# A change to a kernel

A Trainium2 kernel in Tile. Each change is traced through the code before it is run; then its result is given, and at the end why.

## The inputs

From the reference program:

~~~python
D_MODEL = 1024
BATCH = 1
SEQ = 512
DEPTH = 2
CTX_LEN = 256
GRID_W = 64
SGU_HEADS = 4
SGU_HEAD_DIM = 64
SGU_W = SGU_HEADS * SGU_HEAD_DIM
CHUNK = 128
FNET_GROUPS = 4
FNET_GROUP_DIM = 64
FNET_W = FNET_GROUPS * FNET_GROUP_DIM
MLA_HEADS = 4
QK_NOPE_DIM = 128
QK_ROPE_DIM = 64
QK_DIM = QK_NOPE_DIM + QK_ROPE_DIM
V_DIM = 128
Q_LORA = 256
KV_LORA = 128
MLA_W = MLA_HEADS * V_DIM
Q_BLOCK = 128
ROPE_THETA = 10000.0
OFF_U = 0
OFF_V = OFF_U + SGU_W
OFF_F = OFF_V + SGU_W
OFF_Q = OFF_F + FNET_W
OFF_KV = OFF_Q + Q_LORA
OFF_KR = OFF_KV + KV_LORA
IN_W = OFF_KR + QK_ROPE_DIM
MIX_W = SGU_W + FNET_W + MLA_W
N_EXPERTS = 16
EC_FACTOR = 2
D_EXPERT = 512
EPS = 1e-6
kernel_name = "hybrid_dit_sgu_fnet_mla_ecmoe"
_drawn_inputs = setup_inputs
def setup_inputs(seed: int = 0) -> dict:
    key = jax.random.key(seed)
    ks = jax.random.split(key, 22)
    def nrm(k, shape, scale):
        return jax.random.normal(k, shape, jnp.float32) * scale
    return {
        "x": nrm(ks[0], (BATCH, SEQ, D_MODEL), 1.0),
        "c": nrm(ks[1], (BATCH, D_MODEL), 1.0),
        "ctx": nrm(ks[2], (BATCH, CTX_LEN, D_MODEL), 1.0),
        "c_ctx": nrm(ks[3], (D_MODEL,), 1.0),
        "w_ada": nrm(ks[4], (DEPTH, D_MODEL, 6 * D_MODEL), 0.5 * D_MODEL ** -0.5),
        "b_ada": nrm(ks[5], (DEPTH, 6 * D_MODEL), 0.01),
        "w_in": nrm(ks[6], (DEPTH, D_MODEL, IN_W), D_MODEL ** -0.5),
        "sgu_norm": 1.0 + nrm(ks[7], (DEPTH, SGU_W), 0.01),
        "w_sgu": nrm(ks[8], (DEPTH, SGU_HEADS, CHUNK, CHUNK), CHUNK ** -0.5),
        "b_sgu": 1.0 + nrm(ks[9], (DEPTH, SGU_HEADS, CHUNK), 0.01),
        "q_lora_norm": 1.0 + nrm(ks[10], (DEPTH, Q_LORA), 0.01),
        "w_uq": nrm(ks[11], (DEPTH, Q_LORA, MLA_HEADS * QK_DIM), Q_LORA ** -0.5),
        "kv_lora_norm": 1.0 + nrm(ks[12], (DEPTH, KV_LORA), 0.01),
        "w_ukv": nrm(ks[13], (DEPTH, KV_LORA, MLA_HEADS * (QK_NOPE_DIM + V_DIM)), KV_LORA ** -0.5),
        "q_norm": 1.0 + nrm(ks[14], (DEPTH, QK_DIM), 0.01),
        "k_norm": 1.0 + nrm(ks[15], (DEPTH, QK_DIM), 0.01),
        "w_out": nrm(ks[16], (DEPTH, MIX_W, D_MODEL), MIX_W ** -0.5),
        "w_router": nrm(ks[17], (DEPTH, D_MODEL, N_EXPERTS), D_MODEL ** -0.5),
        "w_gate": nrm(ks[18], (DEPTH, N_EXPERTS, D_MODEL, D_EXPERT), D_MODEL ** -0.5),
        "w_up": nrm(ks[19], (DEPTH, N_EXPERTS, D_MODEL, D_EXPERT), D_MODEL ** -0.5),
        "w_down": nrm(ks[20], (DEPTH, N_EXPERTS, D_EXPERT, D_MODEL), D_EXPERT ** -0.5),
    }
def setup_inputs(seed=0):
    import zlib
    import numpy as np
    out = dict(_drawn_inputs(seed))
    spreads = {}
    factors = {'ctx': 4.679,
     'b_ada': 4.495,
     'sgu_norm': 8.0,
     'b_sgu': 8.0,
     'q_lora_norm': 8.0,
     'kv_lora_norm': 8.0,
     'q_norm': 8.0,
     'k_norm': 8.0}
    for name, (base, spread) in spreads.items():
        noise = np.random.default_rng([zlib.crc32(name.encode()), seed]).standard_normal(out[name].shape)
        drawn = base * np.exp(spread * noise) if base else spread * noise
        out[name] = __import__('jax').numpy.asarray(drawn.astype(out[name].dtype))
    for name, factor in factors.items():
        out[name] = (out[name] * factor).astype(out[name].dtype)
    return out
~~~

## The kernel

This version passes the check below. Parts that the changes do not touch are left out, as marked.

~~~python
import math
from contextlib import ExitStack
import numpy as np
import concourse.bass as bass
import concourse.tile as tile
from concourse import mybir
from concourse.masks import make_identity
from concourse._compat import with_exitstack
F32 = mybir.dt.float32
F32R = mybir.dt.float32r
BF16 = mybir.dt.bfloat16
I32 = mybir.dt.int32
U32 = mybir.dt.uint32
AF = mybir.ActivationFunctionType
OP = mybir.AluOpType
AX = mybir.AxisListType
# ... lines 17 to 25 left out
NT2 = 7
FG2 = (3, 7)
FH = 1
PG = lambda l, p, a: p
AW = lambda l, p, a: a
A1 = lambda l, p, a: a if l else p
RP = {"W2": PG, "W3": AW, "four": AW, "Wuq": AW, "Wo": PG}
OV1 = 4
# ... lines 34 to 40 stand in the diff
FK = 2
@with_exitstack
def tile_hybrid_dit(ctx: ExitStack, tc: tile.TileContext, I: dict, out: bass.AP, mark=lambda s: None):
    nc = tc.nc
    D = 1024
    LT, CT = 4, 2
    NE = 16
    act, dve, pool, pe = nc.scalar, nc.vector, nc.gpsimd, nc.tensor
    cst = ctx.enter_context(tc.tile_pool(name="cst", bufs=1))
    pgp = ctx.enter_context(tc.tile_pool(name="pgp", bufs=NPG))
    wk = ctx.enter_context(tc.tile_pool(name="wk", bufs=2))
    st = ctx.enter_context(tc.tile_pool(name="st", bufs=4))
    ps = ctx.enter_context(tc.tile_pool(name="ps", bufs=1, space=PSUM))
    dr = ctx.enter_context(tc.tile_pool(name="dr", bufs=1, space=DRAM))
    uid = [0]
    def nm(s):
        uid[0] += 1
        return f"{s}{uid[0]}"
    def page(dt=F32):
        return pgp.tile([128, PGW], dt, tag="pg", name=nm("pg"), bufs=NPG)
    def awp(dt=F32):
        return pgp.tile([128, PGW], dt, tag="aw", name=nm("aw"), bufs=NAW)
    def psA():
        return ps.tile([128, 1024], F32, tag="A", name=nm("A"), bufs=2)
    def psB():
        return ps.tile([128, 512], F32, tag="B", name=nm("B"), bufs=4)
    def t4(dt=F32):
        return wk.tile([128, 1024], dt, tag="t4", name=nm("t4"), bufs=NT4)
# ... lines 69 to 75 stand in the diff
        return ap.bitcast(F32)
    def copy(o, i, **k):
        act.activation(o, i, AF.Copy, **k)
    def sub(eng, lo, full, hi):
        eng.tensor_tensor(lo, full, f(hi), op=OP.subtract)
# ... lines 81 to 88 stand in the diff
        mm(o, a[1], b[0], False, last)
    def rms(o, ss, n):
        pool.tensor_scalar(o, ss, 1.0 / n, EPS, op0=OP.mult, op1=OP.add)
        e = mhalf[:, :o.shape[-1]]
        if len(o.shape) == 3:
            e = mhalf[:, :1].unsqueeze(1).to_broadcast(list(o.shape))
        pool.tensor_tensor(o, o, e, op=OP.pow)
    def sumsq(acc, src):
        j = t2(BF16) if src.shape[-1] <= 512 else wk.tile([128, 1024], BF16, tag="t2", name=nm("t2"), bufs=NT2)
        act.activation(j[:, :src.shape[-1]], src, AF.Square, accum_out=acc)
# ... lines 99 to 108 left out
    dve.tensor_tensor(sel, ident[:, 0:16], ident[:, 32:48], op=OP.add)
    dve.tensor_tensor(sel, sel, ident[:, 64:80], op=OP.add)
    dve.tensor_tensor(sel, sel, ident[:, 96:112], op=OP.add)
    ccol = cst.tile([128, 2, 8], F32, name="ccol")
    ld(ccol[:, 0, :], I["c"].rearrange("o (p j) -> p (o j)", j=8))
    ld(ccol[:, 1, :], I["c_ctx"].rearrange("(p j) -> p j", j=8))
    cT = cst.tile([128, 8, 32], F32, name="cT")
    pool.memset(cT, 0.0)
    act.activation(cT[:, :, 0:2].rearrange("p j s -> p s j"), ccol, AF.Silu)
    cols = {}
    rows = {}
    mod1 = {}
    mod2 = {}
    adps = {}
    def ada_load(l, hf, u, w):
        v = I["w_ada"][l].rearrange("(p j) n -> p j n", j=8)[:, 2 * u:2 * u + 2]
        for c in range(2):
# ... lines 126 to 139 stand in the diff
            mod1[l] = cst.tile([128, 2, 32], F32, tag="mod1", name=f"mod1_{l}", bufs=2)
            mod2[l] = cst.tile([128, 2, 16], F32, tag="mod2", name=f"mod2_{l}", bufs=2)
        m = mod1[l]
        a = t2()
        copy(a[:, 0:256], p[:, 0:256])
        t = psB()
        for x in range(2):
            pe.transpose(t[:, x * 128:(x + 1) * 128], a[:, x * 128:(x + 1) * 128], ident)
        tv = t[:, 0:256].rearrange("p (b c r w) -> p b c r w", b=2, c=2, r=2)
        def part(v, c):
            return v.rearrange("p (c h r b) -> p c h b r", c=2, h=2, r=2)[:, c, hf]
        for s in range(2):
            for c in range(2):
                dve.tensor_tensor(part(m[:, s, 0:16], c), tv[:, :, c, :, s], part(cols[l][:, 7:23], c), op=OP.add)
        dve.tensor_scalar(m[:, :, 8 + 4 * hf:12 + 4 * hf], m[:, :, 8 + 4 * hf:12 + 4 * hf], 1.0, None, op0=OP.add)
    def ada_unit(l, g, j):
        if j == 0:
            adps[l, g] = psB()
        p = adps[l, g]
        w = awp()
        ld(w[:, 0:2048], I["w_ada"][l].rearrange("(p j) n -> p j n", j=8)[:, j, g * 2048:(g + 1) * 2048])
        for q in range(4):
            mm(p[32 * q:32 * q + 32, :], cT[:, j, :], w[:, q * 512:(q + 1) * 512], j == 0, j == 7)
# ... lines 163 to 165 left out
    def ada_finish(l, g):
        p = adps[l, g]
        a = t2()
        copy(a, p)
        m = mod1[l]
        t = psB()
# ... lines 172 to 176 left out
        for s in range(2):
            dve.tensor_tensor(m[:, s, o:o + 8].rearrange("p (j q) -> p q j", j=2), tv[:, :, js[0]:js[1], s], bv,
                              op=OP.add)
        m = mod2[l]
        for kh in range(2):
            t = psB()
            for k in range(4):
                for h in range(2):
                    mm(t[64 * h:64 * h + 64, k * 128:(k + 1) * 128], a[:, 4 * kh + k::8], ident, True, True)
            tv = t.rearrange("p (k j w) -> p k j w", k=4, j=4)
            for h in range(2):
                o = (0 if g == 1 else 8) + 4 * kh
                dst = m[64 * h:64 * h + 64, :, o:o + 4]
                j = (2 if g == 1 else 0) + h
                bv = cols[l][64 * h:64 * h + 64, 55 + 8 * (g - 1) + 4 * kh:59 + 8 * (g - 1) + 4 * kh]
                dve.tensor_tensor(dst.rearrange("p s k -> p k s"), tv[64 * h:64 * h + 64, :, j, 0:2],
                                  bv.unsqueeze(2).to_broadcast([64, 4, 2]), op=OP.add)
        if g == 2:
            dve.tensor_scalar(m[:, :, 8:16], m[:, :, 8:16], 1.0, None, op0=OP.add)
    def gate_b(g, l, which, s):
        for h in range(2):
            p = psB()
            for k in range(4):
                c = 16 + 8 * (which - 1) + 4 * h + k
                pe.transpose(p[:, k * 128:(k + 1) * 128], mod1[l][:, s, c:c + 1].to_broadcast([128, 128]), ident)
            if h:
                dve.tensor_copy(g[:, 512:1024], p)
            else:
                copy(g[:, 0:512], p)
# ... lines 206 to 214 left out
    def after(a, b):
        tc.add_manual_dep(a.ins, b.ins.name, mybir.DependencyInfo(mybir.DependencyClass.Sync,
                                                                  mybir.DependencyReason.DATA), reason="order")
# ... lines 218 to 224 left out
    def fill(n):
        for _ in range(min(n, len(queue))):
            mark("+ada")
            queue.pop(0)()
            mark("-ada")
# ... lines 230 to 238 left out
    def load_rows(l, r, kn):
        def src(o, n):
            return bass.AP(tensor=I["rowp"].tensor, offset=I["rowp"].offset + l * 640 + o, ap=[[0, 128], [1, n]])
        ld(r, src(0, 512))
        ld(kn, src(512, 128))
        rows[l] = r
    def load_w(src, c0, n, scale=None, later=None, rp=page):
        K = src.shape[0] // 128
        kk = max(1, 2048 // n)
        W = []
        v = src.rearrange("(k p) n -> p k n", p=128)
        for i, k0 in enumerate(range(0, K, kk)):
            m = min(kk, K - k0)
            raw, hi, lo = rp(), page(F32R), page(F32R)
            rv = raw[:, 0:m * n].rearrange("p (k n) -> p k n", k=m)
            hm = m if later is None else m // 2
            for j in range(0, m, hm):
                ld(rv[:, j:j + hm], v[:, k0 + j:k0 + j + hm, c0:c0 + n])
            def fin(i=i, k0=k0, m=m, hi=hi, lo=lo, raw=raw, rv=rv):
                if scale is not None:
                    for j in range(m):
                        dve.tensor_scalar(rv[:, j], rv[:, j], scale[:, k0 + j:k0 + j + 1], None, op0=OP.mult)
                copy(hi[:, 0:m * n], raw[:, 0:m * n])
                sub(pool if i % 2 else dve, lo[:, 0:m * n], raw[:, 0:m * n], hi[:, 0:m * n])
            def part(j, eng, m=m, hi=hi, lo=lo, raw=raw):
                c = slice(j * n, (j + m // 2) * n)
                copy(hi[:, c], raw[:, c])
                sub(eng, lo[:, c], raw[:, c], hi[:, c])
            if later is None:
                fin()
            else:
                later.append(lambda p=part: p(0, dve))
                later.append(lambda p=part, m=m: p(m // 2, pool))
            for j in range(m):
                W.append((hi[:, j * n:(j + 1) * n], lo[:, j * n:(j + 1) * n]))
        return W
    def proj_k(o, H, L, a, W, k, K):
        mm3(o, (H[k][:, a * 128:(a + 1) * 128], L[k][:, a * 128:(a + 1) * 128]), W[k], k == 0, k == K - 1)
    def proj(o, H, L, a, W, fl=()):
        for k in range(len(W)):
            proj_k(o, H, L, a, W, k, len(W))
            if k in fl:
                fill(1)
    def steps(n, *stages):
        S = len(stages)
        def one(i):
            for z in range(S):
                if 0 <= i - z < n:
                    stages[z](i - z)
        return [lambda i=i: one(i) for i in range(n + S - 1)]
# ... lines 289 to 293 left out
        for _, i, j in todo:
            chains[i][j]()
    def rope(tab, src, a, dst, nh):
# ... lines 297 to 305 left out
        dve.tensor_tensor(dst, src, cs.unsqueeze(1).to_broadcast([128, nh, 64]), op=OP.mult)
        dve.tensor_tensor(dst, dst, b[:, 0:64 * nh].rearrange("p (h e) -> p h e", h=nh), op=OP.add)
    def layer(l):
        last = l == 1
        win = I["w_in"][l]
# ... lines 311 to 313 left out
        mark("ln1")
        def ln1_load(s):
            n = CT if s else LT
            src = (c_d if s else x_d) if l == 0 else (xc_d if s else None)
            pgs = [page()[:, 0:2048].rearrange("p (a d) -> p a d", a=2) for _ in range(n // 2)]
            for a in range(n):
                if src is not None:
                    ld(pgs[a // 2][:, a % 2], src[a * 128:(a + 1) * 128, :])
            return pgs
        def ln1(s, pgs):
            n = CT if s else LT
            ss, r = small(4), small(4)
            for a in range(n):
                xa = xi = pgs[a // 2][:, a % 2]
                if l and s == 0:
                    xi = xres[a // 2][:, a % 2]
                sumsq(ss[:, a:a + 1], xi)
                rms(r[:, a:a + 1], ss[:, a:a + 1], D)
                dve.tensor_scalar(xa, xi, r[:, a:a + 1], None, op0=OP.mult)
        w1f = []
        if l == 0:
            load_cols(0)
            xl = ln1_load(0)
            wa = [ada_load(0, 0, u, page()) for u in range(4)]
            W1 = load_w(win, 768, 448, later=w1f)
            wb = [ada_load(0, 1, u, page()) for u in range(4)]
            xcx = ln1_load(1)
            ln1(0, xl)
            mark("+ada")
            for u in range(4):
                ada_half(0, 0, u, wa[u])
            mark("-ada")
            load_cols(1)
        else:
            W1 = load_w(win, 768, 448)
            xl, xcx = ln1_load(0), ln1_load(1)
            ln1(0, xl)
            ln1(1, xcx)
        mark("ht")
        HS = {}
        raws = {}
        pgl, pgc = page(), page()
        rope_t = pgc[:, 1024:1536].rearrange("p (c a d) -> p c a d", c=2, a=4)
        krs = pgc[:, 1536:1920].rearrange("p (i e) -> p i e", i=6)
        def ht_step(s, pgs, hi, lo, i):
            n = CT if s else LT
            w = n * 128
            g = 4 // n
            m = mod1[l]
            t = psB()
            for z in range(g):
                k = i * g + z
                for a in range(n):
                    pe.transpose(t[:, z * w + a * 128:z * w + (a + 1) * 128],
                                 pgs[a // 2][:, a % 2, k * 128:(k + 1) * 128], ident)
            for z in range(g):
                k = i * g + z
                kk = 2048 // w
                o = (k % kk) * w
                h_, l_ = hi[k // kk][:, o:o + w], lo[k // kk][:, o:o + w]
                src = t[:, z * w:(z + 1) * w]
                act.activation(h_, src, AF.Identity, scale=m[:, s, 8 + k:9 + k], bias=m[:, s, k:k + 1])
                u = t2()
                dve.tensor_scalar(u[:, :w], src, m[:, s, 8 + k:9 + k], m[:, s, k:k + 1], op0=OP.mult, op1=OP.add)
                sub(pool if k % 2 else dve, l_, u[:, :w], h_)
# ... lines 379 to 470 stand in the diff
            i = 2 * j
            act.activation(upv[:, i:i + 2], tv[:, :, 0:256], AF.Gelu_apprx_tanh)
            act.activation(vv, tv[:, :, 256:512], AF.Gelu_apprx_tanh)
            for z in range(2):
                sumsq(sv[:, i + z:i + z + 1], vv[:, z])
            rms(rv[:, i:i + 2], sv[:, i:i + 2], 256)
            for z in range(2):
# ... lines 478 to 483 stand in the diff
        flv = flo[:, 0:1536].rearrange("p (i e) -> p i e", i=6)
        for j in range(npair):
            s, a0 = (0, 2 * j) if j < 2 else (1, 0)
            t = psB()
            for z in range(2):
                proj(t[:, z * 256:(z + 1) * 256], HS[s][0], HS[s][1], a0 + z, W3)
                fill(FG3)
            i = 2 * j
            split(t.rearrange("p (z e) -> p z e", z=2), fhv[:, i:i + 2], flv[:, i:i + 2])
        mark("cT")
        rq, rkv = small(8), small(8)
        cTp = {}
        kvpg = page(F32R)
        for s in (0, 1):
            n = CT if s else LT
            w = n * 128
            q_too = not (last and s)
# ... lines 501 to 503 left out
            for a in range(n):
                i = a + 4 * s
                d = raws[s, a]
                if q_too:
                    dve.tensor_scalar(d[:, 0:256], d[:, 0:256], rq[:, i:i + 1], None, op0=OP.mult)
                dve.tensor_scalar(d[:, 256:384], d[:, 256:384], rkv[:, i:i + 1], None, op0=OP.mult)
            def tpose(ft, hi, lo):
                t = psB()
                for a in range(n):
                    pe.transpose(t[:, a * 128:(a + 1) * 128], raws[s, a][:, ft * 128:(ft + 1) * 128], ident)
                split(t[:, 0:w], hi, lo)
                cTp[s, ft] = (hi, lo)
            if q_too:
                qpg = page(F32R)
# ... lines 518 to 521 left out
        after(dve.tensor_tensor(rows[l][:, 256:384], rows[l][:, 256:384], pgc[:, 1920:2048], op=OP.mult), g1_end)
        raw = krs[:, 0:6]
        pool.tensor_tensor(raw, raw, rows[l][:, 448:512].unsqueeze(1).to_broadcast([128, 6, 64]), op=OP.mult)
        kb = t2()[:, 0:256].rearrange("p (a c z i) -> p a c z i", a=4, c=2, z=2)
        kv5 = krs[:, 0:4].rearrange("p a (c z i) -> p a c z i", c=2, z=2)
        sn5 = rope_t[:, 1].rearrange("p a (c z i) -> p a c z i", c=2, z=2)
        for z in range(2):
            for c in range(2):
                pool.tensor_tensor(kb[:, :, c, z], kv5[:, :, c, 1 - z], sn5[:, :, c, z], op=OP.mult)
        dve.tensor_tensor(krs[:, 0:4], krs[:, 0:4], rope_t[:, 0], op=OP.mult)
        dve.tensor_tensor(kv5, kv5, kb, op=OP.add)
# ... lines 533 to 536 left out
        def ypages(s, k0, k1):
            n = CT if s else LT
            w = n * 128
            per = 1024 // w
            for k in range(k0, k1):
                if (k - k0) % per == 0:
                    p = page(F32R)
                o = ((k - k0) % per) * 2 * w
                yT[s, k] = (p[:, o:o + w], p[:, o + w:o + 2 * w])
        mark("sgu")
        ni = 4 if last else 6
        wsr = t2()
# ... lines 549 to 614 left out
        for s in streams:
            def mk(s=s):
# ... lines 617 to 671 left out
        def q_post(i):
# ... lines 673 to 680 left out
            dst = qr[:, 0:256] if s == 0 else q[:, 512:768]
# ... lines 682 to 783 left out
        def att_p(n):
            s, h, a = units[n]
            t = aS[n]
            W = 256 if s else 768
# ... lines 788 to 865 left out
        WT = {}
# ... lines 867 to 874 left out
        def wout_stages(s):
            n = CT if s else LT
            w = n * 128
            src = c_d if s else x_d
            C = WT[s] = dict(ss=small(8), r=small(4))
            g = g1p[:, s * 1024:(s + 1) * 1024]
            ys = ([yT[s, k][0] for k in range(8)], [yT[s, k][1] for k in range(8)])
            C["aff"] = t2()
            if l == 0 and s == 0:
                for z in range(2):
                    xres[z] = page()[:, 0:2048].rearrange("p (a d) -> p a d", a=2)
                for a in range(LT):
                    ld(xres[a // 2][:, a % 2], src[a * 128:(a + 1) * 128, :])
            if s:
                xc = page()[:, 0:2048].rearrange("p (a d) -> p a d", a=2)
                for a in range(n):
                    ld(xc[:, a], src[a * 128:(a + 1) * 128, :])
            for a in range(n):
                C["x", a] = xc[:, a] if s else xres[a // 2][:, a % 2]
            def w_mm(a, h):
                t = C["t", a, h] = psA()[:, 0:512]
                proj(t, ys[0], ys[1], a, Wo[h])
            def w_add(a, h):
                xt, t = C["x", a], C["t", a, h]
                hs = slice(h * 512, (h + 1) * 512)
                u = t2()
                dve.tensor_tensor(u, t, g[:, hs], op=OP.mult)
                dve.tensor_tensor(xt[:, hs], xt[:, hs], u, op=OP.add)
                act.activation(t2()[:, 0:512], xt[:, hs], AF.Square, scale=1.0 / 32,
                               accum_out=C["ss"][:, 2 * a + h:2 * a + h + 1])
            def w_post(a):
# ... lines 906 to 911 left out
                pool.tensor_scalar(r, ss[:, 0:1], ss[:, 1:2], EPS, op0=OP.add, op1=OP.add)
                pool.tensor_tensor(r, r, mhalf[:, 0:1], op=OP.pow)
                dve.tensor_scalar(u, xt, r, None, op0=OP.mult)
                pool.dma_start(xr_d[s][a * 128:(a + 1) * 128, :], u)
            def w_t(a):
                t = [psB(), psB()]
# ... lines 918 to 921 left out
            def w_r(a):
                hT = C["h", a]
                t = psB()
                for k in range(8):
                    mm(t[32 * (k % 4):32 * (k % 4) + 32, 384:512], wr[:, k, :], hT[:, k * 128:(k + 1) * 128],
                       k < 4, k >= 4)
                lgs = t2()[:, 0:128]
                copy(lgs, t[:, 384:512])
                lg = t[:, 0:16]
                mm(lg, lgs, sel, True, True)
                mx, sm, af = small(1), small(1), small(16)
                dve.reduce_max(mx, lg, axis=AX.X)
                dve.tensor_scalar(mx, mx, -1.0, None, op0=OP.mult)
                act.activation(af, lg, AF.Exp, bias=mx, accum_out=sm)
                dve.reciprocal(sm, sm)
                dve.tensor_scalar(af, af, sm, None, op0=OP.mult)
                pe.transpose(t[0:16, 128:256], af, ident)
# ... lines 939 to 964 stand in the diff
            gc = cst.tile([128, 16], F32, tag=f"gc{s}", name=nm("gc"), bufs=1)
            for o in (0, 16):
                dve.tensor_copy(gc[0:64, o // 2:o // 2 + 8], t[0:64, o:o + 16:2])
                dve.tensor_copy(gc[64:128, o // 2:o // 2 + 8], t[64:128, o + 1:o + 16:2])
            ig = cst.tile([64, 16], I32, tag=f"ig{s}", name=nm("ig"), bufs=1)
            dve.tensor_copy(ig, t[0:64, 16:32])
            sc = ig
            if s:
                sc = cst.tile([64, 16], I32, tag="isc", name=nm("isc"), bufs=1)
                dve.tensor_scalar(sc, t[0:64, 16:32], 2.0, hcol, op0=OP.mult, op1=OP.add)
            R[s] = (gc, ig, sc)
        Wt = {}
        M = {}
        def wpages(names, p, kt):
            kk = kt // 2
            n = 2048 // kk
            for z in range(2):
                for name, i in ((name, i) for name in names for i in range(2)):
                    g = awp() if (kt == 4 and z == 1) else page()
                    wload(g[:, 0:2048], I[name][l, 2 * p + i].rearrange("(p k) n -> p (k n)", k=kt)
# ... lines 985 to 987 left out
        def loads_gu(p):
            if p < 8:
                mark("moe")
                wpages(("w_gate", "w_up"), p, 8)
        def loads_d(p):
            if p < 8:
                mark("moe")
                wpages(("w_down",), p, 4)
        xc2 = xc_d.rearrange("n (h d) -> (n h) d", h=2)
        def prep(s, p):
            ig = R[s][1]
            xg = t4()
            if s == 0:
                for i in range(2):
                    e = 2 * p + i
                    pool.indirect_dma_start(out=xg[64 * i:64 * i + 64], out_offset=None, in_=xr_d[0],
                                            in_offset=bass.IndirectOffsetOnAxis(ap=ig[:, e:e + 1], axis=0))
            else:
                for i in range(4):
                    e = 2 * p + i
                    pool.indirect_dma_start(out=xg[32 * i:32 * i + 32], out_offset=None, in_=xr_d[1],
                                            in_offset=bass.IndirectOffsetOnAxis(ap=ig[0:32, e:e + 1], axis=0))
            M["xg", s, p] = xg
        def prep_t(s, p):
            xg = M["xg", s, p]
            t = [psB(), psB()]
# ... lines 1014 to 1020 left out
        def gu(s, p):
            xs = M["xs", s, p]
            if s == 0:
                t = psA()
                for z, name in enumerate(("w_gate", "w_up")):
                    for k in range(8):
                        for i in range(2):
                            mm(t[64 * i:64 * i + 64, z * 512:(z + 1) * 512],
                               xs[:, k * 128 + 64 * i:k * 128 + 64 * i + 64], Wt[name, p, i, k], k == 0, k == 7)
                hd = t2()
                act.activation(hd, t[:, 0:512], AF.Silu)
                dve.tensor_tensor(hd, hd, t[:, 512:1024], op=OP.mult)
            else:
                t = psB()
                for k in range(8):
                    for q in range(4):
                        i = q % 2
                        b = k * 128 + 64 * (p % 2) + 32 * i
                        mm(t[32 * q:32 * q + 32], xs[:, b:b + 32], Wt["w_up" if q >= 2 else "w_gate", p, i, k],
                           k == 0, k == 7)
                hd = t2()
                act.activation(hd[64:128], t[0:64], AF.Silu)
                dve.tensor_tensor(hd[64:128], hd[64:128], t[64:128], op=OP.mult)
            M["hd", s, p] = hd
        def th_(s, p):
            hd = M["hd", s, p]
            t = psB()
            r = slice(64, 128) if s else slice(0, 128)
            w = 64 if s else 128
            for k in range(4):
                pe.transpose(t[:, k * w:(k + 1) * w], hd[r, k::4], ident[r, r])
            hT = t2()
            copy(hT[:, 0:4 * w], t[:, 0:4 * w])
            M["hT", s, p] = hT
        def dn(s, p):
            hT = M["hT", s, p]
            gc, ig, sc = R[s]
            t = psB() if s else psA()
            if s == 0:
                for k in range(4):
                    for h in range(2):
                        for i in range(2):
                            mm(t[64 * i:64 * i + 64, h * 512:(h + 1) * 512],
                               hT[:, k * 128 + 64 * i:k * 128 + 64 * i + 64],
                               Wt["w_down", p, i, k][:, h * 512:(h + 1) * 512], k == 0, k == 3)
                yh, yl = t4(F32R), t4(F32R)
                for h in range(2):
                    hs = slice(h * 512, (h + 1) * 512)
                    dve.scalar_tensor_tensor(t[:, hs], t[:, hs], gc[:, p:p + 1], gb[:, hs], op0=OP.mult, op1=OP.mult)
                copy(yh, t)
                sub(dve, yl, t, yh)
                oh = t2(F32R)
                dve.tensor_scalar(oh, iota, gc[:, 8 + p:9 + p], None, op0=OP.is_equal)
                M["y", p] = (yh, yl, oh)
                return
            for k in range(4):
                for q in range(4):
                    i, h = q // 2, q % 2
                    mm(t[32 * q:32 * q + 32, 0:512], hT[:, k * 64 + 32 * i:k * 64 + 32 * i + 32],
                       Wt["w_down", p, i, k][:, h * 512:(h + 1) * 512], k == 0, k == 3)
            y = t2()
            dve.scalar_tensor_tensor(y, t[:, 0:512], gc[:, p:p + 1], gh, op0=OP.mult, op1=OP.mult)
            for i in range(2):
                e = 2 * p + i
                pool.indirect_dma_start(out=xc2, out_offset=bass.IndirectOffsetOnAxis(ap=sc[:, e:e + 1], axis=0),
                                        in_=y[64 * i:64 * i + 64], in_offset=None, compute_op=OP.add)
        def scat(p):
            yh, yl, oh = M["y", p]
            for a in range(LT):
                xa = xres[a // 2][:, a % 2]
                for h in range(2):
                    hs = slice(h * 512, (h + 1) * 512)
                    t = psB()
                    o1 = oh[:, a * 128:(a + 1) * 128]
                    mm(t, o1, yh[:, hs], True, False)
                    mm(t, o1, yl[:, hs], False, True)
                    dve.tensor_tensor(xa[:, hs], xa[:, hs], t, op=OP.add)
                if last and p == 7:
                    ld(out_d[a * 128:(a + 1) * 128, :], xa)
        if not last:
            mark("wout1")
            n1, m1, d1, p1, q1, r1 = wout_stages(1)
            mark("wout0")
            n0, m0, d0, p0, q0, r0 = wout_stages(0)
            T = [(m1, d1, a) for a in range(n1)] + [(m0, d0, a) for a in range(n0)]
            skew(len(T), lambda i: T[i][0](T[i][2], 0), lambda i: T[i][1](T[i][2], 0))
            mark("wout1")
            skew(n1, lambda a: m1(a, 1), p1, q1)
            mark("wout0")
            m0(0, 1)
            for a in range(n1):
                r1(a)
            router_a(1)
# ... lines 1114 to 1128 stand in the diff
            mark("wout0")
            n0, m0, d0, p0, q0, r0 = wout_stages(0)
            skew(n0, lambda a: m0(a, 0), lambda a: d0(a, 0))
            skew(n0, lambda a: m0(a, 1), p0, q0, r0)
            loads_gu(0)
# ... lines 1134 to 1139 stand in the diff
            loads_d(0)
            prep(0, 0)
            prep(0, 1)
            prep_t(0, 0)
            gu(0, 0)
            for p in range(8):
                loads_gu(p + 2)
                loads_d(p + 1)
                if p + 1 < 8:
                    prep_t(0, p + 1)
                if p + 2 < 8:
                    prep(0, p + 2)
                if p + 1 < 8:
                    gu(0, p + 1)
                th_(0, p)
                dn(0, p)
                if p:
# ... lines 1157 to 1163 stand in the diff
            gu(0, 0)
            for p in range(8):
                loads_gu(p + 2)
                loads_d(p + 1)
                if p + 1 < 8:
                    prep_t(0, p + 1)
                if p + 2 < 8:
                    prep(0, p + 2)
                if p % 2 == 0 and p + 2 < 8:
                    prep(1, p + 2)
                if p + 1 < 8:
                    gu(0, p + 1)
                th_(0, p)
# ... lines 1177 to 1186 stand in the diff
    for l in range(2):
        if l:
            for hf in range(2):
                for u in range(4):
                    queue.append(lambda hf=hf, u=u: ada_half(1, hf, u, ada_load(1, hf, u, awp())))
        for g in (1, 2):
            for j in range(8):
# ... lines 1194 to 1196 left out
    mark(f"free {tile.free_sbuf_bytes_per_partition(tc)}")
def _consts():
# ... lines 1199 to 1202 left out
    rope = np.zeros((2, 512, 64), f32)
    for c, pos in enumerate((n // 64, n % 64)):
        ang = (pos.astype(f32)[:, None] * freqs.astype(f32)).astype(f32).astype(np.float64)
        rope[0, :, c * 32:c * 32 + 16] = np.cos(ang)
        rope[0, :, c * 32 + 16:c * 32 + 32] = np.cos(ang)
        rope[1, :, c * 32:c * 32 + 16] = -np.sin(ang)
        rope[1, :, c * 32 + 16:c * 32 + 32] = np.sin(ang)
# ... lines 1210 to 1220 left out
    return {"rope": rope, "dftn": dftn, "dftd": dftd}
def _arrays(inputs):
# ... lines 1223 to 1227 left out
    for l in range(2):
        cp.append(np.concatenate([a["b_sgu"][l].T, a["q_lora_norm"][l].reshape(2, 128).T,
                                  a["kv_lora_norm"][l].reshape(1, 128).T, a["b_ada"][l].reshape(48, 128).T,
                                  a["b_ada"][l, 3072:4096].reshape(128, 8),
                                  a["b_ada"][l, 4096:5120].reshape(128, 8)], axis=1))
    o["colp"] = np.ascontiguousarray(np.stack(cp))
    o["rowp"] = np.ascontiguousarray(np.concatenate([a["sgu_norm"], a["q_norm"], a["k_norm"][:, 128:],
                                                         a["k_norm"][:, :128]], axis=1))
    o.update(_consts())
    return {k: np.ascontiguousarray(v) for k, v in o.items()}
_OUTS = [((1, 512, 1024), "float32")]
def kernel(**inputs):
# ... lines 1240 to 1244 left out
    for name, a in _arrays(inputs).items():
        arrays[f"in_{name}_dram"] = a
        args[name] = nc.dram_tensor(f"in_{name}_dram", a.shape, mybir.dt.from_np(a.dtype), kind="ExternalInput").ap()
    shape, dtype = _OUTS[0]
    o = nc.dram_tensor("out_0_dram", shape, mybir.dt.from_np(np.dtype(dtype)), kind="ExternalOutput").ap()
# ... lines 1250 to 1253 left out
~~~

## The check

Each version is built for the chip and then run in the instruction-level simulator with its race detector on. The run must end, and the outputs must be finite and agree with the reference within bounds. A version can fail by a data race, a semaphore race, a deadlock, NaN or inf, wrong values, a read of memory that it has not written, or a refusal by the build. The simulator fills memory that was never written with NaN and refuses most reads of bytes that still belong to an earlier tile. Tile gives a tile its slot at its first write; tiles of one tag take their slots in the order in which the code first writes them, while other ready work may be reordered; a deadlock over slots is found when the kernel is built.

## Change 1, to the kernel above

~~~diff
--- before.py
+++ after.py
@@ -34,7 +34,7 @@
 OV2 = 0
 XW = 4
 KVS = lambda m, p, r, s, t: (m, p, r, s, t)
-FS = 1
+FS = 2
 FG3 = 1
 FX = 0
 FQ = 1
@@ -69,7 +69,7 @@
     def t2(dt=F32):
         return wk.tile([128, 512], dt, tag="t2", name=nm("t2"), bufs=NT2)
     def small(w, dt=F32):
-        return st.tile([128, w], dt, tag=f"s{w}", name=nm("s"), bufs=2 if w > 32 else 6)
+        return st.tile([128, w], dt, tag=f"s{w}", name=nm("s"), bufs=4 if w == 16 else 6)
     def ld(o, i):
         return nc.sync.dma_start(o, i)
     def f(ap):
@@ -81,8 +81,10 @@
     def split(src, hi, lo, eng=None):
         copy(hi, src)
         sub(eng or dve, lo, src, hi)
+    lastmm = [None]
     def mm(o, a, b, first, last):
-        pe.matmul(o, a, b, start=first, stop=last, skip_group_check=True)
+        lastmm[0] = pe.matmul(o, a, b, start=first, stop=last, skip_group_check=True)
+        return lastmm[0]
     def mm3(o, a, b, first, last):
         mm(o, a[0], b[0], first, False)
         mm(o, a[0], b[1], False, False)
@@ -126,14 +128,16 @@
             ld(w[:, 0:2048].rearrange("p (j c n) -> p j c n", j=2, c=2)[:, :, c],
                v[:, :, c * 1024 + hf * 512:c * 1024 + (hf + 1) * 512])
         return w
-    def ada_half(l, hf, u, w):
+    def ada_half(l, hf, u, w, dep=None):
         if u == 0:
             adps[l, 0, hf] = psB()
         p = adps[l, 0, hf]
         for j in range(2):
             for q in range(4):
-                mm(p[32 * q:32 * q + 32, 0:256], cT[:, 2 * u + j, :],
-                   w[:, j * 1024 + q * 256:j * 1024 + (q + 1) * 256], u + j == 0, u + j == 4)
+                x = mm(p[32 * q:32 * q + 32, 0:256], cT[:, 2 * u + j, :],
+                       w[:, j * 1024 + q * 256:j * 1024 + (q + 1) * 256], u + j == 0, u + j == 4)
+                if dep and j + q == 0:
+                    after(x, dep)
         if u < 3:
             return
         if hf == 0:
@@ -379,92 +383,110 @@
                 HS[s][0].append(h_)
                 HS[s][1].append(l_)
         ssq, sskv, sskr = small(8), small(8), small(8)
-        for s in (0, 1):
+        hl, acc, w2f = {}, {}, []
+        def ht(s, i):
+            mark("ht")
+            if s not in HS:
+                n = CT if s else LT
+                HS[s] = ([], [])
+                hl[s] = [page(F32R) for _ in range(n // 2)], [page(F32R) for _ in range(n // 2)]
+            ht_step(s, xcx if s else xl, *hl[s], i)
+        def g1(s, i):
+            mark("ht")
             n = CT if s else LT
-            pgs = xcx if s else xl
-            HS[s] = ([], [])
-            hi = [page(F32R) for _ in range(n // 2)]
-            lo = [page(F32R) for _ in range(n // 2)]
             nq = 0 if (last and s) else 256
-            acc = [psA() for _ in range(n // 2)]
-            g = 4 // n
-            wd = nq + 192
-            def g1(i):
-                for z in range(g):
-                    k = i * g + z
-                    Wk = [None] * k + [tuple(x[:, 256 - nq:448] for x in W1[k])]
-                    for a in range(n):
-                        proj_k(acc[a // 2][:, (a % 2) * 512:(a % 2) * 512 + wd], HS[s][0], HS[s][1], a, Wk, k, 8)
-            if s:
-                W2 = load_w(win, 0, 512, rp=RP["W2"](l, page, awp))
-            else:
-                load_rows(l, pgl[:, 1536:2048], pgc[:, 1920:2048])
-                ld(rope_t, I["rope"].rearrange("c (a p) d -> p c a d", p=128))
-            if l == 0 and s == 0:
-                def hts(k):
-                    mark("ht")
-                    ht_step(s, pgs, hi, lo, k)
-                def adb(u):
-                    mark("+ada")
-                    ada_half(0, 1, u, wb[u])
-                    mark("-ada")
-                hts(0)
-                w1f[0]()
-                hts(1)
-                w1f[1]()
-                hts(2)
-                w1f[2]()
-                adb(0)
-                hts(3)
-                w1f[3]()
-                adb(1)
-                g1(0)
-                adb(2)
-                g1(1)
-                adb(3)
-                for k in range(2, 8):
-                    if k < 6:
-                        hts(k + 2)
-                    mark("ht")
-                    g1(k)
-                    if k == 2:
-                        ln1(1, xcx)
-                    if k >= 4:
-                        fill(FS)
-            else:
-                for x in steps(8 // g, lambda i: ht_step(s, pgs, hi, lo, i), g1):
-                    x()
-                    fill(FH)
+            if s not in acc:
+                if s:
+                    acc[s] = [psB()[:, 0:nq + 192] for _ in range(2)]
+                else:
+                    p2 = [psA() for _ in range(2)]
+                    acc[s] = [p2[a // 2][:, (a % 2) * 512:(a % 2) * 512 + nq + 192] for a in range(4)]
+            for k in range(i * (4 // n), (i + 1) * (4 // n)):
+                Wk = [None] * k + [tuple(x[:, 256 - nq:448] for x in W1[k])]
+                for a in range(n):
+                    proj_k(acc[s][a], HS[s][0], HS[s][1], a, Wk, k, 8)
+        def g1_post(s):
+            n = CT if s else LT
+            nq = 0 if (last and s) else 256
             for a in range(n):
-                i = a + 4 * s
                 dst = (pgc if s else pgl)[:, a * 384:(a + 1) * 384]
-                src = acc[a // 2][:, (a % 2) * 512:(a % 2) * 512 + wd]
-                dve.tensor_copy(dst[:, 256 - nq:384], src[:, 0:wd - 64])
-                copy(krs[:, i], src[:, wd - 64:wd])
+                src = acc[s][a]
+                dve.tensor_copy(dst[:, 256 - nq:384], src[:, 0:nq + 128])
+                copy(krs[:, a + 4 * s], src[:, nq + 128:nq + 192])
                 raws[s, a] = dst
+        def squares(o, src, junk):
+            n = src.shape[1]
+            jv = junk[:, 0:n * src.shape[2]].rearrange("p (a e) -> p a e", a=n)
+            act.activation(jv, src, AF.Square)
+            return dve.reduce_sum(o, jv, axis=AX.X)
+        def g1_sq(s):
+            n = CT if s else LT
             rv3 = (pgc if s else pgl)[:, 0:384 * n].rearrange("p (a e) -> p a e", a=n)
             sl = slice(4 * s, 4 * s + n)
-            def squares(o, src, junk):
-                jv = junk[:, 0:n * src.shape[2]].rearrange("p (a e) -> p a e", a=n)
-                act.activation(jv, src, AF.Square)
-                return dve.reduce_sum(o, jv, axis=AX.X)
             squares(sskv[:, sl], rv3[:, :, 256:384], t2())
-            if nq:
+            if not (last and s):
                 squares(ssq[:, sl], rv3[:, :, 0:256], t4())
-            g1_end = squares(sskr[:, sl], krs[:, sl], t2())
-        mark("G2")
-        W3 = load_w(win, 512, 256, rp=RP["W3"](l, page, awp))
+            return squares(sskr[:, sl], krs[:, sl], t2())
+        def consts():
+            load_rows(l, pgl[:, 1536:2048], pgc[:, 1920:2048])
+            ld(rope_t, I["rope"].rearrange("c (a p) d -> p c a d", p=128))
+        if l == 0:
+            def adb(u):
+                mark("+ada")
+                ada_half(0, 1, u, wb[u], lastmm[0])
+                mark("-ada")
+            ht(0, 0)
+            w1f[0]()
+            ht(0, 1)
+            w1f[1]()
+            ht(0, 2)
+            w1f[2]()
+            g1(0, 0)
+            adb(0)
+            ht(0, 3)
+            w1f[3]()
+            g1(0, 1)
+            adb(1)
+            g1(0, 2)
+            adb(2)
+            adb(3)
+            ht(0, 4)
+            ht(0, 5)
+            g1(0, 3)
+            W2 = load_w(win, 0, 512, later=w2f, rp=RP["W2"](l, page, awp))
+            consts()
+            fill(FS)
+            ln1(1, xcx)
+            for k in range(4, 8):
+                if k < 6:
+                    ht(0, k + 2)
+                g1(0, k)
+                fill(FS)
+        else:
+            ht(0, 0)
+            consts()
+            for k in range(8):
+                if k < 7:
+                    ht(0, k + 1)
+                if k == 3:
+                    W2 = load_w(win, 0, 512, later=w2f, rp=RP["W2"](l, page, awp))
+                g1(0, k)
         rv, sv = small(8), small(8)
         up, vhi, vlo = page(), page(F32R), page(F32R)
         upv = up[:, 0:1536].rearrange("p (i e) -> p i e", i=6)
         vhv = vhi[:, 0:1536].rearrange("p (i e) -> p i e", i=6)
         vlv = vlo[:, 0:1536].rearrange("p (i e) -> p i e", i=6)
         npair = 2 if last else 3
-        for j in range(npair):
+        g2t = {}
+        def g2(j, z):
+            mark("G2")
             s, a0 = (0, 2 * j) if j < 2 else (1, 0)
-            t = psA()
-            for z in range(2):
-                proj(t[:, z * 512:(z + 1) * 512], HS[s][0], HS[s][1], a0 + z, W2, FG2)
+            if z == 0:
+                g2t[j] = psA()
+            t = g2t[j]
+            proj(t[:, z * 512:(z + 1) * 512], HS[s][0], HS[s][1], a0 + z, W2, FG2)
+            if z == 0:
+                return
             tv = t.rearrange("p (z e) -> p z e", z=2)
             v = t2()
             vv = v.rearrange("p (z e) -> p z e", z=2)
@@ -478,6 +500,29 @@
                 dve.scalar_tensor_tensor(vv[:, z], vv[:, z], rv[:, i + z:i + z + 1], rows[l][:, 0:256],
                                          op0=OP.mult, op1=OP.mult)
             split(vv, vhv[:, i:i + 2], vlv[:, i:i + 2])
+        for x in w2f:
+            x()
+        g1_post(0)
+        ht(1, 0)
+        ht(1, 1)
+        g2(0, 0)
+        g1(1, 0)
+        ht(1, 2)
+        g2(0, 1)
+        g1(1, 1)
+        ht(1, 3)
+        g2(1, 0)
+        g1(1, 2)
+        g1(1, 3)
+        g1_post(1)
+        g1_sq(0)
+        g1_end = g1_sq(1)
+        mark("G2")
+        W3 = load_w(win, 512, 256, rp=RP["W3"](l, page, awp))
+        g2(1, 1)
+        for j in range(2, npair):
+            g2(j, 0)
+            g2(j, 1)
         mark("G3")
         fhi, flo = page(F32R), page(F32R)
         fhv = fhi[:, 0:1536].rearrange("p (i e) -> p i e", i=6)
@@ -939,26 +984,45 @@
                 dve.tensor_copy(C["aff"][0:16, a * 128:(a + 1) * 128], t[0:16, 128:256])
             return n, w_mm, w_add, w_post, w_t, w_r
         R = {}
-        def router_a(s):
-            n = CT if s else LT
-            w = n * 128
-            aa = [WT[s]["aff"][0:16, 0:w], t2()[0:16, 0:w]]
-            cap = 2 * w // NE
-            tk = t2()[0:16]
-            vals, xf, ix = tk[:, 0:128], tk[:, 128:256], tk[:, 256:320].bitcast(U32)
+        def top(s, c0, w, cap):
+            aff = WT[s]["aff"]
+            b2 = t2()[0:16]
+            aa = [aff[0:16, c0:c0 + w], b2[:, 0:w]]
+            vals, xf = (st.tile([128, 64], F32, tag="rt", name=nm("rt"), bufs=4)[0:16, 0:cap] for _ in range(2))
+            ix = b2[:, 256:256 + cap].bitcast(U32)
             for q in range(cap // 8):
                 v8 = vals[:, 8 * q:8 * q + 8]
                 dve.max(v8, aa[q % 2])
                 if q < cap // 8 - 1:
                     dve.match_replace(aa[(q + 1) % 2], v8, aa[q % 2], -1.0)
                 dve.max_index(ix[:, 8 * q:8 * q + 8], v8, aa[q % 2])
-            R[s] = dict(vals=vals, xf=xf, ix=ix, cap=cap)
+            if c0:
+                dve.tensor_scalar(xf, ix, float(c0), None, op0=OP.add)
+            else:
+                dve.tensor_copy(xf, ix)
+            return vals, xf
+        def router_a(s):
+            R[s] = top(s, 0, 256, 32 if s else 64)
+        def router_m(s):
+            va, xa = R[s]
+            vb, xb = top(s, 256, 256, 64)
+            rv, rx = vb[:, ::-1], xb[:, ::-1]
+            m = t2()[0:16]
+            mk, dx = m[:, 0:64], m[:, 64:128]
+            dve.tensor_tensor(mk, va, rv, op=OP.is_ge)
+            dve.tensor_tensor(dx, xa, rx, op=OP.subtract)
+            dve.tensor_tensor(va, va, rv, op=OP.max)
+            dve.tensor_tensor(dx, dx, mk, op=OP.mult)
+            dve.tensor_tensor(xa, dx, rx, op=OP.add)
         def router_b(s):
-            vals, xf, ix, cap = (R[s][x] for x in ("vals", "xf", "ix", "cap"))
-            for q in range(1, 128 // cap):
-                dve.tensor_copy(vals[:, q * cap:(q + 1) * cap], vals[:, 0:cap])
-            for q in range(128 // cap):
-                dve.tensor_copy(xf[:, q * cap:(q + 1) * cap], ix[:, 0:cap])
+            va, xa = R[s]
+            cap = 32 if s else 64
+            tk = t2()[0:16]
+            vals, xf = tk[:, 0:128], tk[:, 128:256]
+            dve.tensor_copy(vals.rearrange("p (q c) -> p q c", c=cap),
+                            va.unsqueeze(1).to_broadcast([16, 128 // cap, cap]))
+            dve.tensor_copy(xf.rearrange("p (q c) -> p q c", c=cap),
+                            xa.unsqueeze(1).to_broadcast([16, 128 // cap, cap]))
             t = psB()
             pe.transpose(t[:, 0:16], vals, ident[0:16, 0:16])
             pe.transpose(t[:, 16:32], xf, ident[0:16, 0:16])
@@ -1114,15 +1178,18 @@
             router_b(1)
             prep(1, 0)
             loads_gu(0)
+            loads_d(0)
             loads_gu(1)
             mark("wout0")
             skew(n0, lambda a: m0(a, 1) if a else None, p0, q0, r0)
             prep_t(1, 0)
             mark("wout0")
             router_a(0)
+            router_m(0)
             mark("moe")
             gu(1, 0)
-            gu(1, 1)
+            th_(1, 0)
+            dn(1, 0)
             mark("wout0")
             router_b(0)
         else:
@@ -1134,6 +1201,7 @@
             loads_gu(1)
             mark("wout0")
             router_a(0)
+            router_m(0)
             router_b(0)
         mark("moe")
         if last:
@@ -1157,7 +1225,6 @@
                     scat(p - 1)
             scat(7)
         else:
-            loads_d(0)
             prep(0, 0)
             prep(0, 1)
             prep_t(0, 0)
@@ -1177,10 +1244,11 @@
                 dn(0, p)
                 if p % 2 == 1 and p + 1 < 8:
                     prep_t(1, p + 1)
-                if p and p + 1 < 8:
+                if p + 1 < 8:
                     gu(1, p + 1)
-                th_(1, p)
-                dn(1, p)
+                if p:
+                    th_(1, p)
+                    dn(1, p)
                 if p:
                     scat(p - 1)
             scat(7)
~~~

### Trace

1. The diff, hunk by hunk.
 - `FS` goes from 1 to 2.
 - `small` gives tag s16 four slots and every other width six.
 - `mm` records its instruction in `lastmm[0]` and returns it.
 - `ada_half` takes `dep` and calls `after(x, dep)` on its first matmul.
 - G1 becomes `ht`, `g1`, `g1_post` and `g1_sq`. Stream 1 accumulates in two `psB` tiles instead of a `psA`. W2 is loaded with `later=w2f`.
 - `g2(j, z)` is interleaved with G1 of stream 1.
 - The router works on 256-column halves (`top`), merged by `router_m`, with a new tag "rt" ([128,64] F32, bufs 4).
 - In layer 0, `loads_d(0)`, `th_(1,0)` and `dn(1,0)` move forward and `gu(1,1)` moves back into the loop.

2. `after(a, b)` makes a follow b, as in `after(dve.tensor_tensor(rows...), g1_end)`. At `adb(0)` the dep is the last matmul of `g1(0, 0)`. At `adb(3)` it is the last matmul of `adb(2)`. Each dep was traced earlier, so these edges alone close no cycle. Queue callers leave `dep=None`, which skips the call.

3. Are all G1 trips present and in order? In layer 0, ht runs 0,1,2,3,4,5, then 6 at k=4 and 7 at k=5. g1 runs 0,1,2,3, then 4..7. `w1f[3]` (k 6,7) comes before g1(0,1), and w1f[0] before g1(0,0). `adb(3)` finishes the hf=1 columns of mod1 before `ht(0, 4)` reads `m[:, s, 12]`. In layer 1, `ht(0, k+1)` precedes `g1(0, k)`. Stream 1 has i=0..3 with 4//2=2 k values each, giving k=0..7, and `ht(1, i)` always comes before `g1(1, i)`. `ln1(1, xcx)` runs before `ht(1, 0)` in both layers.

4. Widths. With nq=256 the accumulator is 448 wide, and `x[:, 0:448]` matches. With nq=0 it is 192, against `x[:, 256:448]`. `g1_post` copies nq+128 columns to `dst[:, 256-nq:384]` and 64 to krs. Each psB tile is 512 fp32, one bank, so the start flags of the two accumulators clear separate banks. The Trainium skill's PSUM page makes the cleared region the whole bank on the quadrants the matmul writes, and no bank is shared here.

5. Can psB (4 slots) lock? Two are held from g1(1,0) to `g1_post(1)`. Fills inside g2 may hold one `adps`. One slot then rotates among ht and the transposes in `ada_half` or `ada_finish`. Each of those is written, read by ACT or DVE, and released without needing another psB. `ada_finish` has one `t` live at a time in the printed lines. Three held plus one rotating makes progress, provided two adps are never open together. The queue order of the finishes (lines 1194 to 1196) is left out.

6. psA: stream 0 takes both slots, and `g1_post(0)` reads them before `g2(0, 0)`. Then g2(0) and g2(1) take one each. `g2(2, 0)` waits for the Gelu reads of g2(0).

7. W2 split: n=512, kk=4, m=4, so parts are 0:1024 and 1024:2048. Two groups give four closures, all run before the first g2. `scale` is None, so `part` loses nothing.

8. Page slots, layer 1, before g1(1): xres 2, W1 hi/lo 4, xcx 1, pgl/pgc 2, HS0 4, W2 hi/lo 4, HS1 2 = 19 once the raws are free. The former order held the same 19 when HS1 was first written. First-write order matters: `hi[1]` and `lo[1]` of HS0 are written at ht(0,4), which comes before the W2 raw load at k==3 (the ht call stands first in that trip), and in layer 0 before W2 after ht(0,5). So W2 raws cannot stand ahead of pages that xl's release needs.

9. New: up, vhi and vlo are wanted while W1 and xcx are still live, making 22. If NPG (left out) is smaller, does this lock? The Gelu into `up` waits. HS1's pages precede it in tag order, so ht(1,2), ht(1,3) and g1(1,1..3) need no further page. They end W1 and xcx, and five slots come free. The held `v` and junk tiles are a few of seven t2 slots. Only a delay follows. W3's hi and lo come after vlo.

10. s8: ssq, sskv, sskr, rv, sv, rq, rkv are seven for six slots. sv and rv are now written first and die with the last g2, so rkv can get a slot. g1_sq runs after g1_post for both streams, and `g1_end` is the stream 1 krs reduction. The ssq junk is 4*256=1024, which is exactly t4.

11. `consts()` writes rows and the rope table in pgl and pgc before g2 reads `rows[l][:, 0:256]`. g1_post writes pgl 0:1536, below the rows at 1536.

12. Fills: the layer 0 G1 had 4+5=9 and now has 5×2=10. Layer 1 had 9+5=14 and now has none in G1. Whether the queue is drained before its gates are read depends on lines left out. The units layer 1's `ht` needs (its mod1) belong to layer 0's fills, which did not shrink.

13. Router. `top`: b2 holds a 256-column copy at 0:256 and ix at 256:320, disjoint within 512. Round q reads `aa[q%2]` and writes the other buffer; `max_index` searches the unreplaced one. For c0=256, ix gets +256 in fp32, exact. Merge: va and vb are descending top-64 lists; `max(va[i], vb[63-i])` is the top 64 set of the union. The index is `(xa-rx)*mk + rx`, with `mk` computed before `va` is overwritten. Slot order is no longer sorted, yet gate and index stay paired in the same column, and gather, gate and one-hot scatter need no order.

14. `vb[:, ::-1]` is a step of -1 on the free axis. The Trainium skill's VectorE page names step ±1 among legal patterns for the fast mode, so the engine can do it. How the slice lowers is not printed and stays a small build risk. In `router_b` the broadcast [16,2,64] or [16,4,32] fills 128 columns.

15. rt slots, layer 0: stream 1 takes two, router_a(0) two, and router_m two more once `router_b(1)` has read the first pair. That read comes before in code. The tag adds 1 KiB per partition; the total cannot be formed.

16. MoE: `dn(1, 0)` needs `Wt["w_down", 0]`, now loaded ahead; R[1] from router_b(1); gh, which no printed line sets between the two positions; and hT from `th_(1,0)`. The loop gives gu(1,1..7) and th_/dn(1,1..7), each once. gu(1,1) uses the xs of prep_t(1,0), as before. Pages gu0 8, d0 2 and gu1 8: blocked gu1 loads wait on gu(0,0) and gu(1,0), neither of which needs gu1. Scatters into xc2 remain tracked on one DRAM tensor.

17. No fault follows from the printed lines. The riskiest new access is the early write of up/vhi/vlo with W1 live, closed by HS1's first write in ht(1,0) before g2(0,0). What remains open is the slot constants, the queue drain in layer 1 and the reversed slice. The expectation is a pass, with a build-time deadlock over slots the likeliest alternative.

Verdict before the run: it passes the check (chance of passing: 77 in 100).

### Result

The version passed the check.

## Why change 1 passed

A near version deadlocked:

~~~text
DeadlockException: Deadlock detected!
Tile pg660_3604 (needed by I-3605, InstDMACopy from kernel.py::74) is waiting for a slot of tag 'pg' of pool 'pgp' (bufs=18); all of that tag's slots are held by pg576_3102, pg591_3166, pg592_3167, pg645_3574, pg646_3576, pg647_3578, pg648_3580, pg649_3582, pg650_3584, pg651_3586, pg652_3588, pg653_3590, pg654_3592, pg655_3594, pg656_3596, pg657_3598, pg658_3600, pg659_3602.
If the tiles on a line above must be live at the same time, raise bufs= for their tag or give some of them another tag.
  line 1316, in kernel: with _tile.TileContext(nc) as tc:
~~~

From that version to this one:

~~~diff
--- before.py
+++ after.py
@@ -1179,4 +1179,5 @@
             prep(1, 0)
             loads_gu(0)
+            loads_d(0)
             loads_gu(1)
             mark("wout0")
@@ -1188,5 +1189,6 @@
             mark("moe")
             gu(1, 0)
-            gu(1, 1)
+            th_(1, 0)
+            dn(1, 0)
             mark("wout0")
             router_b(0)
@@ -1224,5 +1226,4 @@
             scat(7)
         else:
-            loads_d(0)
             prep(0, 0)
             prep(0, 1)
@@ -1244,8 +1245,9 @@
                 if p % 2 == 1 and p + 1 < 8:
                     prep_t(1, p + 1)
-                if p and p + 1 < 8:
+                if p + 1 < 8:
                     gu(1, p + 1)
-                th_(1, p)
-                dn(1, p)
+                if p:
+                    th_(1, p)
+                    dn(1, p)
                 if p:
                     scat(p - 1)
~~~

The near version breaks on the order of waits on tag `pg` before layer 0's `router_b(0)`. With 18 slots, `loads_gu(0)` and `loads_gu(1)` ask for 8 pages each. The near version's message lists 18 holders. The consecutive names pg645 to pg659 are likely all eight of gate/up pair 0 and seven of pair 1. pg660 is then pair 1's last `w_up` page. pg591 and pg592 are likely `xres`; pg576 is not identified.

The near version ran `gu(1, 1)` before `router_b(0)`. Its `hd = t2()` is first written by the Silu. That reads only the gate rows `t[0:64]`, while pg660 feeds `t[96:128]`; but all the products precede it in code, and two engines on one PSUM bank of a tile are kept in code order, so it waits for the k = 4..7 products from pg660 too. `tk = t2()[0:16]` in `router_b(0)` is a later tile of the same tag, so it is first written later. `gu(0, 0)` needs R[0], which `router_b(0)` fills, and only `gu(0, 0)` finishes the use of pair 0's pages. So pg660 waited on itself.

Here `th_(1, 0)` and `dn(1, 0)` stand there instead. Of the expert weights they need only pair 0's and those of `loads_d(0)`, whose two `pg` pages now precede pair 1's. If the same three other pages are held, 3, 8 and 2 make 13, leaving five slots for pair 1. Its last three pages wait for `gu(0, 0)`, and nothing ahead of that reads them. `gu(1, 1)` comes later, in the loop's first trip.

The deciding rule, first writes of one tag in code order, is the stated rule of the build. The cycle is read from code and message.

The trace in hindsight. The forecast was right. Step 16 decided it: "blocked gu1 loads wait on gu(0,0) and gu(1,0), neither of which needs gu1". It did not spell out the `t2` chain through `router_b(0)`, and step 17 ranked the early up/vhi/vlo write as riskier.

Step 8 is false: "The former order held the same 19". The message gives bufs=18 and the change leaves NPG alone, so at most 18 pages can be held. Step 9's "making 22" is built on that 19, but it counts pages wanted, not held.

Steps 5, 9, 12 and 15 rested on left-out lines. The pass settles the slot, queue and reversed-slice doubts for this build and simulator only; nothing on a chip was run.

To carry over. When weight prefetch oversubscribes a page tag, check that no reader of the last prefetched pages precedes, in code or in the first-write order of another tag, the work that releases the earlier pages. Any load into the page tag that is needed by that work, or by work that stands ahead of it in such an order (here `dn(1, 0)`), has to come ahead of the oversubscribed one.
